# A change to a kernel

A Trainium2 kernel in raw Bass. Each change is traced through the code before it is run; then its result is given, and at the end why.

## The inputs

From the reference program:

~~~python
D_MODEL = 1024
BATCH = 1
SEQ = 512
DEPTH = 2
GRID_W = 64
CTX_LEN = 256
HEAD_DIM = 64
ROPE_BASE = 10000.0
EPS = 1e-6
NEG = -1e30
A_Q_HEADS = D_MODEL // (2 * HEAD_DIM)
A_KV_HEADS = 2
WINDOW = 128
BLOCK = 128
B_DV = 128
B_DK = 64
B_HEADS = D_MODEL // (2 * B_DV)
GATE_RANK = 16
GATE_TAU = 16.0
GLA_CHUNK = 64
C_HEADS = D_MODEL // HEAD_DIM
NA_ROWS = 8
NA_COLS = 16
NA_QCOLS = 16
NA_KCOLS = 32
D_FF = -(-8 * D_MODEL // (3 * 256)) * 256
A_Q = A_Q_HEADS * HEAD_DIM
A_KV = A_KV_HEADS * HEAD_DIM
B_QK = B_HEADS * B_DK
B_V = B_HEADS * B_DV
AB_SIZES = (A_Q, A_KV, A_KV, B_QK, B_QK, B_V, B_V, GATE_RANK, GATE_RANK)
AB_SPLITS = [int(s) for s in np.cumsum(AB_SIZES)[:-1]]
AB_IN = int(sum(AB_SIZES))
AB_OUT = A_Q + B_V
N_EVEN = (DEPTH + 1) // 2
N_ODD = DEPTH // 2
kernel_name = "hybrid_window_gla_natten_dit_block"
_drawn_inputs = setup_inputs
def setup_inputs(seed: int = 0) -> dict:
    key = jax.random.key(seed)
    ks = jax.random.split(key, 24)
    f32 = jnp.float32
    nrm = lambda k, shape, fan_in: jax.random.normal(k, shape, f32) * fan_in ** -0.5
    gain = lambda k, shape: 1.0 + 0.02 * jax.random.normal(k, shape, f32)
    return {
        "x": jax.random.normal(ks[0], (BATCH, SEQ, D_MODEL), f32),
        "c": jax.random.normal(ks[1], (BATCH, D_MODEL), f32),
        "ctx": jax.random.normal(ks[2], (BATCH, CTX_LEN, D_MODEL), f32),
        "c_ctx": jax.random.normal(ks[3], (D_MODEL,), f32),
        "w_mod": 0.5 * nrm(ks[4], (DEPTH, D_MODEL, 6 * D_MODEL), D_MODEL),
        "b_mod": 0.02 * jax.random.normal(ks[5], (DEPTH, 6 * D_MODEL), f32),
        "g_mix_pre": gain(ks[6], (DEPTH, D_MODEL)),
        "g_mix_post": gain(ks[7], (DEPTH, D_MODEL)),
        "g_ffn_pre": gain(ks[8], (DEPTH, D_MODEL)),
        "g_ffn_post": gain(ks[9], (DEPTH, D_MODEL)),
        "w_ffn_in": nrm(ks[10], (DEPTH, D_MODEL, 2 * D_FF), D_MODEL),
        "w_ffn_out": nrm(ks[11], (DEPTH, D_FF, D_MODEL), D_FF),
        "ab_w_in": nrm(ks[12], (N_EVEN, D_MODEL, AB_IN), D_MODEL),
        "ab_w_out": nrm(ks[13], (N_EVEN, AB_OUT, D_MODEL), AB_OUT),
        "a_sink": jax.random.normal(ks[14], (N_EVEN, A_Q_HEADS), f32),
        "gla_gate_f_w": nrm(ks[15], (N_EVEN, GATE_RANK, B_QK), GATE_RANK),
        "gla_gate_f_b": 0.1 * jax.random.normal(ks[16], (N_EVEN, B_QK), f32),
        "gla_gate_b_w": nrm(ks[17], (N_EVEN, GATE_RANK, B_QK), GATE_RANK),
        "gla_gate_b_b": 0.1 * jax.random.normal(ks[18], (N_EVEN, B_QK), f32),
        "gla_norm_g": gain(ks[19], (N_EVEN, B_V)),
        "na_w_in": nrm(ks[20], (N_ODD, D_MODEL, 3 * D_MODEL), D_MODEL),
        "na_w_out": nrm(ks[21], (N_ODD, D_MODEL, D_MODEL), D_MODEL),
        "na_rel_bias": 0.1 * jax.random.normal(ks[22], (N_ODD, C_HEADS, 2 * NA_ROWS - 1, 2 * NA_COLS - 1), f32),
    }
def setup_inputs(seed=0):
    import zlib
    import numpy as np
    out = dict(_drawn_inputs(seed))
    spreads = {}
    factors = {'g_mix_pre': 4.401,
     'g_mix_post': 7.03,
     'g_ffn_pre': 5.18,
     'g_ffn_post': 7.042,
     'a_sink': 64.0,
     'gla_gate_f_b': 5.285,
     'gla_gate_b_b': 6.475,
     'gla_norm_g': 8.0,
     'na_rel_bias': 8.0}
    for name, (base, spread) in spreads.items():
        noise = np.random.default_rng([zlib.crc32(name.encode()), seed]).standard_normal(out[name].shape)
        drawn = base * np.exp(spread * noise) if base else spread * noise
        out[name] = __import__('jax').numpy.asarray(drawn.astype(out[name].dtype))
    for name, factor in factors.items():
        out[name] = (out[name] * factor).astype(out[name].dtype)
    return out
~~~

## The kernel

This version passes the check below. Parts that the changes do not touch are left out, as marked.

~~~python
from contextlib import ExitStack
import numpy as np
import concourse.bass as bass
from concourse import mybir
F32, F32R, BF16 = mybir.dt.float32, mybir.dt.float32r, mybir.dt.bfloat16
ALU, ACT = mybir.AluOpType, mybir.ActivationFunctionType
AX = mybir.AxisListType.X
P = 128
D = 1024
KT = D // P
SEQ, CTX = 512, 256
LT, CT = SEQ // P, CTX // P
NT = LT + CT
# ... lines 14 to 16 left out
FH = FT // 2
AQ, AKV, BQK, BV, RANK = 512, 128, 256, 512, 16
# ... lines 19 to 29 left out
RAW, RING, ACC = 3, 3, 2
BIAS_ROW = 31
BIAS_HEAD = 15 * BIAS_ROW
BIAS_PAD = 16
BIAS_RUN = 7 * BIAS_ROW + 48
L_TILES, C_TILES = list(range(LT)), list(range(LT, NT))
UNIT = 1024
def constants():
# ... lines 38 to 41 left out
    cos, sin = np.zeros((P, SEQ), np.float32), np.zeros((P, SEQ), np.float32)
    for p in range(P):
        a = ang[(p % 64) // 32][p % 16]
        cos[p] = np.cos(a)
        sin[p] = np.sin(a) * (-1.0 if p % 32 < 16 else 1.0)
# ... lines 47 to 57 left out
    tri = np.stack([same & (q <= k), same & (q >= k)], 1).astype(np.float32)
    return {"k_ident": np.eye(P, dtype=np.float32), "k_cos": cos, "k_sin": sin, "k_window": window,
            "k_near": near.reshape(P, LT * 3 * P), "k_tri": tri.reshape(P, 2 * P)}
# ... lines 61 to 67 stand in the diff
        for block, k in w_mod[:n]:
            l, i = divmod(block, 6)
            units.append(("acc", [("tm", 0, D, a["w_mod"][l, k * P:(k + 1) * P, i * D:(i + 1) * D])]))
        del w_mod[:n]
    def fm(w, parts):
        src = w.rearrange("(k p) n -> p k n", p=P)
        units.append(("split", [("fm", at, width, src[:, :, c:c + width]) for at, c, width in parts]))
    def tm(w, k, parts):
        units.append(("split", [("tm", at, width, w[k * P:(k + 1) * P, c:c + width]) for at, c, width in parts]))
    def ffn_in(name, l, js, n_mod=0):
        begin(name)
        for n, j in enumerate(js):
            fm(a["w_ffn_in"][l], [(0, j * P, P)])
            modulations(n_mod if n > 1 else 0)
            fm(a["w_ffn_in"][l], [(0, DFF + j * P, P)])
            modulations(n_mod if n else 0)
    def rows(name, w, ks, n_mod=0):
        begin(name)
# ... lines 86 to 95 stand in the diff
        tm(w, k, [(0, C_AV, AKV), (AKV, C_BV, BV)])
        modulations(int(k >= 2) + int(k >= 6))
# ... lines 98 to 133 left out
def build(nc, a, out):
    units, start = weight_units(a)
# ... lines 136 to 141 left out
    ring_no, in_ring, landed_value, count = [], ([], []), [], {}
    for u, (kind, parts) in enumerate(units):
        acc = kind == "acc"
# ... lines 145 to 151 left out
    def sp(name):
        return kind_no[start[name]]
# ... lines 154 to 158 left out
    with ExitStack() as ctx:
        def sb(name, shape, dt=F32, scope=ctx):
            return scope.enter_context(nc.sbuf_tensor(name, shape, dt))
        x_res = sb("x_res", [P, NT, D])
        h_hi = sb("h_hi", [P, KT, TOK], F32R)
        h_lo = sb("h_lo", [P, KT, TOK], F32R)
        w_raw = sb("w_raw", [P, RAW, UNIT])
# ... lines 166 to 170 left out
            sb("before", [P, D], scope=early)
            bias_m = sb("bias_m", [P, 2, 3 * P], scope=early)
            rel_last = sb("rel_last", [P, 8, BIAS_RUN], scope=early)
        gate_b = sb("gate_b", [P, 2, D])
        xs = sb("xs", [P, 2, D])
        full = sb("full", [P, KT, P])
        junk = sb("junk", [P, D], BF16)
        ident = sb("ident", [P, P])
        ident_b = sb("ident_b", [P, P], BF16)
        window_b = sb("window_b", [P, 2 * P], BF16)
        near_b = sb("near_b", [P, LT, 3 * P], BF16)
        tri = sb("tri", [P, 2, P])
        bias_col = sb("bias_col", [P, 96])
        par_col = sb("par_col", [P, 84])
        c_col = sb("c_col", [P, KT, 2])
# ... lines 186 to 203 left out
            mask_in = sb("mask_in", [P, 2 * P + LT * 3 * P], scope=s0)
# ... lines 205 to 213 left out
                cos = sb("cos", [P, SEQ], scope=s2)
                sin = sb("sin", [P, SEQ], scope=s2)
# ... lines 216 to 234 left out
            mod_acc = sb("mod_acc", [P, 2, D], scope=s1)
            mod_raw = sb("mod_raw", [P, ACC, UNIT], scope=s1)
        with ExitStack() as s1:
            c_q = sb("c_q", [P, KT, SEQ], scope=s1)
            c_k = sb("c_k", [P, KT, TOK], scope=s1)
            c_v = sb("c_v", [P, NT, D], scope=s1)
# ... lines 241 to 243 left out
        PS = ctx.enter_context(nc.psum_tensor("ps", [P, 8, 512], F32))
        def ps(bank, lo, hi, p0=0, p1=P):
            return PS[p0:p1].rearrange("p b n -> p (b n)")[:, bank * 512 + lo:bank * 512 + hi]
        def sem(name):
            return ctx.enter_context(nc.semaphore(name))
        landed = [sem(f"w_landed{i}") for i in range(RAW)]
# ... lines 250 to 255 stand in the diff
        (small_done, par_turned, par_done, c_done) = map(sem, ("small_done", "par_turned", "par_done", "c_done"))
        (mod_copied, mod_turned, mod_done, mod_der) = map(sem, ("mod_copied", "mod_turned", "mod_done", "mod_der"))
        (gb_ready, gb_done) = map(sem, ("gb_ready", "gb_done"))
        (pre_ssq, pre_ms, pre_rs, pre_xs, pre_tr, pre_full, pre_hi, pre_lo) = map(sem, (
            "pre_ssq", "pre_ms", "pre_rs", "pre_xs", "pre_tr", "pre_full", "pre_hi", "pre_lo"))
        (post_y, post_ssq, post_ms, post_rs, post_n, post_x) = map(sem, (
            "post_y", "post_ssq", "post_ms", "post_rs", "post_n", "post_x"))
        (v_act, v_dve, fe_act, fe_dve, rope_m, rope_done, bo_done, fe1_act) = map(sem, (
            "v_act", "v_dve", "fe_act", "fe_dve", "rope_m", "rope_done", "bo_done", "fe1_act"))
        (ff_silu, ff_full, ff_hi, ff_lo, half_done) = map(sem, ("ff_silu", "ff_full", "ff_hi", "ff_lo", "half_done"))
        at_c, at_b = sem("at_c"), sem("at_b")
# ... lines 267 to 279 left out
        for name, tiles in TM:
            tm_base[name] = (n, tiles)
            n += tiles - 1
        PRE = {"mix0": 0, "ffn0L": 6, "ffn0C": 10, "mix1": 12, "ffn1L": 18}
# ... lines 284 to 291 left out
        def wait_tm(eng, name, i, k_units):
            base, tiles = tm_base[name]
            if i == tiles - 1:
# ... lines 295 to 306 stand in the diff
            raw = unit_of_split[u]
            width = sum(w for _, _, w, _ in units[raw][1]) * (KT if units[raw][1][0][0] == "fm" else 1)
            eng.wait_ge(w_hi_done, u + 1)
            if u >= RING:
                eng.wait_ge(w_used, u - RING + 1)
            eng.tensor_tensor(w_lo[:, u % RING, 0:width], w_raw[:, ring_no[raw] % RAW, 0:width],
                              w_hi[:, u % RING, 0:width].bitcast(F32), ALU.subtract).then_inc(low_ready(u)[0], 1)
# ... lines 314 to 346 left out
        def post_add(eng, name, i, t):
            eng.wait_ge(post_n, POST[name] + i + 1)
            eng.tensor_tensor(x_res[:, t, :], x_res[:, t, :], post_place(name, i), ALU.add).then_inc(post_x, 1)
        posts_before = {"mix0": 0, "ffn0L": 4, "ffn0C": 6, "ffn1L": 0}
        PRE_MOD = {"mix0": (0, 0), "ffn0L": (3, 1), "ffn0C": (3, 1), "mix1": (6, 2), "ffn1L": (9, 3)}
# ... lines 352 to 358 stand in the diff
            n_post = posts_before.get(name, 10 if i < LT else 12)
            if n_post:
# ... lines 361 to 363 left out
        def s_cols(layer, a):
            t = STEPS[layer][a][0]
            return (len(local_tiles(t)) + CT) * P
# ... lines 367 to 376 stand in the diff
                src = a[name].rearrange("l (r n) -> (l r) n", n=P)
                n = src.shape[0]
                sync.dma_start(par_rows[at:at + n, 1, :], src).then_inc(par_in, 16)
                at += n
            for src in (a["c"].rearrange("b (r n) -> (b r) n", n=P), a["c_ctx"].rearrange("(r n) -> r n", n=P)):
# ... lines 382 to 391 stand in the diff
                    sync.dma_start(acc_slot(n), parts[0][3]).then_inc(acc_landed[n % ACC], 16)
                    continue
                if n >= RAW:
                    v = in_ring[0][n - RAW]
                    if units[v][0] == "direct":
                        sync.wait_ge(w_direct, kind_no[v] + 1)
# ... lines 398 to 400 left out
                for layout, at, width, src in parts:
                    dst = w_raw[:, n % RAW, :]
                    if layout == "fm":
                        dst = dst.rearrange("p (k n) -> p k n", k=KT)
                        dst = dst[:, :, at:at + width]
# ... lines 406 to 413 left out
        def _(pool):
# ... lines 415 to 418 left out
            def feed(s):
                while fed[0] <= s:
                    if not by_dve[fed[0]]:
                        low_part(pool, fed[0])
                    fed[0] += 1
# ... lines 424 to 435 left out
            for i in range(NT):
                pre("mix0", i)
# ... lines 438 to 444 stand in the diff
            for i in range(LT):
                pre("ffn0L", i)
# ... lines 447 to 460 left out
            feed(sp("qk1") + 1)
            for i in range(CT):
# ... lines 463 to 470 stand in the diff
                run = bass.AP(run.tensor, run.offset,
                              [list(run.ap[0]), [-8, 2 * len(near)], [-BIAS_ROW, 8], [-1, 8]])
                split = lambda x: x.rearrange("p (b r c) -> p b r c", r=8, c=8)
                pool.wait_ge(rel_in, 16 * 32)
                if i == 0:
                    pool.wait_ge(pre_tr, PRE["mix1"] + NT)
                if i >= 2:
                    pool.wait_ge(at_r, STEP0[1] + i - 1)
# ... lines 479 to 485 stand in the diff
                if 0 < i <= LT:
# ... lines 487 to 491 left out
        def _(act):
# ... lines 493 to 499 left out
            def feed(s):
                while fed[0] <= min(s, n_kind["split"] - 1):
                    u = fed[0]
                    raw = unit_of_split[u]
                    width = sum(w for _, _, w, _ in units[raw][1]) * (KT if units[raw][1][0][0] == "fm" else 1)
                    act.wait_ge(landed[ring_no[raw] % RAW], landed_value[raw])
                    if u >= RING:
                        act.wait_ge(w_used, u - RING + 1)
                    act.activation(w_hi[:, u % RING, 0:width], w_raw[:, ring_no[raw] % RAW, 0:width],
                                   ACT.Copy).then_inc(w_hi_done, 1)
                    fed[0] += 1
# ... lines 511 to 514 left out
            def pre_high(name, i, tiles):
                n, t = PRE[name] + i, tiles[i]
                lc, (b, j) = int(t >= LT), PRE_MOD[name]
                act.wait_ge(pre_tr, n + 1)
                free_full(act, name, i)
                act.wait_ge(mod_der, 2 * j + 1)
                act.wait_ge(mod_done, b + 1)
                for k in range(KT // 2):
                    last = act.activation(*turned(name, t, k, n), ACT.Identity, bias=mod_col[:, b, lc, k:k + 1], scale=pre_a[:, j, lc, k:k + 1])
                last.then_inc(pre_half, 1)
                act.wait_ge(pre_half, n + 1)
                act.wait_ge(pre_full, n + 1)
                act.activation(tile_of(h_hi, name, t), full_tile(name, t), ACT.Copy).then_inc(pre_hi, 1)
# ... lines 528 to 536 left out
            def gate_rows(b, n_lc):
                for lc in range(n_lc):
                    act.wait_ge(gb_ready, gb_base[b] + lc + 1)
                    if gb_after[b]:
                        act.wait_ge(post_n, gb_after[b])
                    act.activation(gate_b[:, lc, :], ps(4 + 2 * lc, 0, D), ACT.Copy).then_inc(gb_done, 1)
            def ffn_in(name, n_js, width, hooks=None):
                s, f0 = sp(name), FI[name]
                for j in range(n_js):
                    f = f0 + j
                    feed(s + 2 * j + RING - 1)
                    act.wait_ge(w_used, s + 2 * j + 1)
                    if f >= 2:
# ... lines 550 to 563 stand in the diff
                    a, n = a0 + i, s_cols(layer, i)
# ... lines 565 to 571 left out
                def high(gi):
                    t, grp, _ = steps[8 * gi]
                    act.wait_ge(at_f, g0 + gi + 1)
                    for f in range(4):
                        dst, order = group_out(layer, t, grp, f)
                        last = act.activation(dst(h_hi), order(ps(6 + gi % 2, f * P, (f + 1) * P)), ACT.Copy)
                    last.then_inc(at_hi, 1)
                n_pairs = len(steps) // 2
                for p in range(n_pairs + 4):
# ... lines 581 to 620 stand in the diff
                    dst, fn, scale = b_k[:, i - 8], ACT.Copy, 1.0
                elif i < 14:
                    dst, fn, scale = b_o[:, i - 10], ACT.Silu, 1.0
                else:
                    dst, fn, scale = r_t[0:32], ACT.Copy, 1.0
# ... lines 626 to 632 stand in the diff
                    act.wait_ge(at_lo, n_groups[0])
# ... lines 634 to 639 left out
            for t in range(NT):
                act.wait_ge(gl_cum, t + 1)
                src = ps(6 + t % 2, 0, 512).rearrange("p (m n) -> p m n", m=4)
                act.activation(qg[:, :, t * P:(t + 1) * P], src, ACT.Exp, scale=1.0 / 16).then_inc(gl_eq, 1)
                act.activation(kg[:, :, t * P:(t + 1) * P], src, ACT.Exp, scale=-1.0 / 16).then_inc(gl_ek, 1)
            def gla_high(t):
                act.wait_ge(gl_full, t + 1)
                act.activation(h_hi[:, 4:8, t * P:(t + 1) * P],
                               b_q[:].rearrange("p a n -> p (a n)")[:, 0:512].rearrange("p (h n) -> p h n", h=4),
                               ACT.Copy).then_inc(gl_hi, 1)
            for t in range(NT):
# ... lines 651 to 654 left out
                if t:
# ... lines 656 to 662 stand in the diff
            for i in range(LT):
                pre_square("ffn0L", i, L_TILES, (post_x, POST["out0L"] + i + 1))
# ... lines 665 to 669 left out
            for i in range(CT):
                post_square("out0C", i, KT)
# ... lines 672 to 678 stand in the diff
            hooks = {j: (lambda i=j: (post_square("fo0L", i) if i < LT else None,
                                      pre_square("mix1", i - 1, L_TILES, (post_x, POST["fo0L"] + i)) if i else None))
# ... lines 681 to 689 left out
            for i in range(16):
# ... lines 691 to 697 left out
                if i == KT:
                    act.wait_ge(pre_tr, PRE["mix1"] + NT)
                    for part in range(16):
                        act.dma_start(*rel_load(1, part)).then_inc(rel_in, 16)
                if i < KT:
                    act.activation(c_q[:, i, :], ps(bank, 0, SEQ), ACT.Copy, scale=SCALE).then_inc(fe1_act, 1)
                    if i == 4:
                        for t in C_TILES:
                            pre_high("mix1", t, range(NT))
                else:
# ... lines 708 to 721 stand in the diff
                if 0 < i <= LT:
# ... lines 723 to 732 left out
        def _(dve):
            def pre_scale(name, i, tiles):
                n = PRE[name] + i
                dve.wait_ge(pre_rs, n + 1)
                if n >= 2:
                    dve.wait_ge(pre_tr, n - 1)
                dve.tensor_scalar(xs[:, n % 2, :], x_res[:, tiles[i], :], rs_pre[:, n:n + 1], None,
                                  ALU.mult).then_inc(pre_xs, 1)
# ... lines 741 to 754 left out
            def pre_rest(name, tiles, scaled=0):
                for i in range(scaled, min(2, len(tiles))):
                    pre_scale(name, i, tiles)
                for i in range(len(tiles)):
                    pre_modulate(name, i, tiles)
                    if 2 <= i + 2 < len(tiles):
                        pre_scale(name, i + 2, tiles)
                    pre_low(name, i, tiles)
# ... lines 763 to 775 left out
            def take_half(name, k_units):
                for i in range(LT):
                    wait_tm(dve, name, i, k_units)
                    dve.tensor_copy(y_half[:, i, :], ps(2 * i, 0, D)).then_inc(half_done, 1)
            def add_half(name, short, k_units):
                for i in range(LT):
# ... lines 782 to 806 stand in the diff
                        else:
                            last = dve.scalar_tensor_tensor(acc[:, v, :], w, c_col[:, k, v:v + 1], acc[:, v, :],
                                                            ALU.mult, ALU.add)
                    last.then_inc(w_acc, 1)
                    acc_done[0] += 1
            def modulation(b, bank=7):
                l, i = divmod(b, 6)
                dve.wait_ge(mod_turned, b + 1)
                bias = bias_col[:, b * KT:(b + 1) * KT]
                bias = bass.AP(bias.tensor, bias.offset, [list(bias.ap[0]), [0, 2], [1, KT]])
                dve.tensor_tensor(mod_col[:, b], ps(bank, 0, 2 * KT).rearrange("p (k v) -> p v k", v=2), bias,
                                  ALU.add).then_inc(mod_done, 1)
                if i in (0, 3):
                    return
                which = {1: 0, 2: 0, 4: 1, 5: 1}[i]
                gain = {1: 0, 2: 16, 4: 32, 5: 48}[i] + l * KT
                gain = par_col[:, gain:gain + KT]
                gain = bass.AP(gain.tensor, gain.offset, [list(gain.ap[0]), [0, 2], [1, KT]])
                dve.wait_ge(mod_done, b + 1)
                if i in (1, 4):
                    dve.scalar_tensor_tensor(pre_a[:, 2 * l + which], mod_col[:, b], 1.0, gain, ALU.add,
                                             ALU.mult).then_inc(mod_der, 1)
                else:
                    dve.tensor_tensor(gate_col[:, 2 * l + which], mod_col[:, b], gain, ALU.mult).then_inc(mod_der, 1)
            fed = [0]
            def feed(s):
                while fed[0] <= s:
                    if by_dve[fed[0]]:
                        low_part(dve, fed[0])
                    fed[0] += 1
# ... lines 837 to 858 left out
            def attention(layer):
# ... lines 860 to 914 left out
                def low(gi):
                    t, grp, _ = steps[8 * gi]
                    dve.wait_ge(at_hi, g0 + gi + 1)
                    for f in range(4):
                        dst, order = group_out(layer, t, grp, f)
                        last = dve.tensor_tensor(dst(h_lo), order(ps(6 + gi % 2, f * P, (f + 1) * P)),
# ... lines 921 to 928 left out
                n_pairs = len(steps) // 2
                for p in range(n_pairs + 5):
                    earlier = (lambda: evacuate(2 * p - 2)) if 0 < p <= n_pairs else (lambda: None)
# ... lines 932 to 940 left out
                    if 0 < p <= n_pairs:
# ... lines 942 to 960 stand in the diff
                dve.tensor_copy(a_v[:, t, :], ps(6, t * P, (t + 1) * P)).then_inc(v_dve, 1)
            for i in range(15):
                s = sp("in0") + i
                if i < 6:
                    dst = (a_q[:, i] if i < 4 else a_k[:, i - 4])[:, 0:SEQ]
# ... lines 966 to 988 left out
            for t in range(NT):
# ... lines 990 to 994 left out
                for d in range(2):
                    last = dve.tensor_tensor(qg[:, 2 * d:2 * d + 2, cols], qg[:, 2 * d:2 * d + 2, cols],
# ... lines 997 to 999 left out
                for d in range(2):
                    last = dve.tensor_tensor(kg[:, 2 * d:2 * d + 2, cols], kg[:, 2 * d:2 * d + 2, cols],
# ... lines 1002 to 1027 left out
            def gla_mask(t):
# ... lines 1029 to 1031 left out
                for d in range(2):
                    m = tri[:, d]
                    m = bass.AP(m.tensor, m.offset, [list(m.ap[0]), [0, 2], [1, P]])
                    for b in range(2):
                        last = dve.tensor_tensor(
# ... lines 1037 to 1040 left out
            for t in range(NT):
# ... lines 1042 to 1044 left out
                for b in range(2):
                    last = dve.tensor_tensor(on.rearrange("p (a b n) -> p b a n", a=2, b=2)[:, b],
# ... lines 1047 to 1063 left out
            pre_rest("ffn0L", L_TILES)
            for i in range(CT):
# ... lines 1066 to 1072 stand in the diff
            ffn_in(("fi0L", 1), FH, SEQ, {0: lambda: modulation(8), 5: lambda: modulation(9),
                                          9: lambda: modulation(10)})
# ... lines 1075 to 1114 left out
        def _(pe):
            readers = {}
            def claim(*banks):
                for b in banks:
                    for s, v in readers.pop(b, ()):
                        pe.wait_ge(s, v)
            def read_by(banks, *who):
                for b in banks:
                    readers[b] = who
# ... lines 1124 to 1171 left out
                return not (name == "v0" and c == 0 and i not in (0, 4))
            def h_act(x, k, t):
# ... lines 1174 to 1199 stand in the diff
                                       start=True, stop=True)
                mm.then_inc(mod_turned, 1)
                read_by((7,), (mod_done, b + 1))
            def pre_turn(name, tiles):
                for i in tiles:
                    n = PRE[name] + i
                    b = pre_bank(name, n)
                    claim(b, b + 1)
                    pe.wait_ge(pre_xs, n + 1)
                    for k in range(KT):
                        mm = pe.transpose(ps(b, k * P, (k + 1) * P), xs[:, n % 2, k * P:(k + 1) * P], ident[:])
                    mm.then_inc(pre_tr, 1)
                    read_by((b, b + 1), (pre_full, n + 1), (pre_half, n + 1))
            def gate_rows(j, n_lc):
                pe.wait_ge(mod_der, 2 * j + 2)
                for lc in range(n_lc):
                    claim(4 + 2 * lc, 5 + 2 * lc)
                    for k in range(KT):
                        col = gate_col[:, j, lc, k:k + 1]
                        mm = pe.matmul(ps(4 + 2 * lc, k * P, (k + 1) * P),
                                       bass.AP(col.tensor, col.offset, [list(col.ap[0]), [0, P]]), ident[:],
                                       start=True, stop=True)
                    mm.then_inc(gb_ready, 1)
                    read_by((4 + 2 * lc, 5 + 2 * lc), (gb_done, gb_base[j] + lc + 1))
# ... lines 1224 to 1245 left out
            def ffn_out(name, fi, n_units, tiles, width, base):
                f0 = FI[fi]
                hid = {"hi": hid_hi, "lo": hid_lo}
# ... lines 1249 to 1255 stand in the diff
                    todo = []
                    claim(0, 1, 2, 3)
# ... lines 1258 to 1305 left out
                def values(i):
# ... lines 1307 to 1312 left out
                    for j, u in enumerate(keys):
                        v = a_v[:, u, 64 * (h // 4):64 * (h // 4) + 64] if layer == 0 else \
                            c_v[:, u, (8 * grp + h) * 64:(8 * grp + h + 1) * 64]
                        mm = pe.matmul(ps(bank, h * 64, h * 64 + 64), prob_t[:, i % 2, j * P:(j + 1) * P], v,
# ... lines 1317 to 1320 left out
                def turn_group(gi):
# ... lines 1322 to 1325 left out
                    for f in range(4):
                        mm = pe.transpose(ps(bank, f * P, (f + 1) * P), full[:, 4 * (g % 2) + f, :], ident[:])
                    mm.then_inc(at_f, 1)
                    read_by((bank,), (at_lo, g + 1))
# ... lines 1330 to 1336 stand in the diff
                        turn_group(p // 4 - 1)
                    if 0 < p <= n_pairs:
# ... lines 1339 to 1370 stand in the diff
            for t in range(NT):
                pe.matmul(ps(t, 0, 512), r_t[:, t * P:(t + 1) * P], gw[:], start=True, stop=True).then_inc(gl_z, 1)
                read_by((t,), (gl_la, t + 1))
            for t in range(NT):
                claim(6 + t % 2)
                pe.wait_ge(gl_la, t + 1)
                for m in range(4):
                    mm = pe.matmul(ps(6 + t % 2, m * P, (m + 1) * P), la[:, t, m * P:(m + 1) * P], tri[:, m // 2],
                                   start=True, stop=True)
                mm.then_inc(gl_cum, 1)
# ... lines 1381 to 1453 left out
                read_by((b, b + 1), (post_n, POST["out0L"] + i + 1))
            tm_product("out0C", KT, h_act, C_TILES, two_halves("out0C"), before=lambda i: claim(4 + 2 * i, 5 + 2 * i),
# ... lines 1456 to 1464 stand in the diff
                read_by((2 * i, 2 * i + 1), (half_done, i + 1))
            ffn_in(("fi0L", 1), FH, 0, SEQ, {0: lambda: modulation(8), 5: lambda: modulation(9),
# ... lines 1467 to 1479 left out
            for i in range(16):
# ... lines 1481 to 1484 left out
                else:
                    claim(bank, bank + 1)
                    pe.wait_ge(pre_lo, PRE["mix1"] + NT)
# ... lines 1488 to 1493 left out
            claim(*range(8))
# ... lines 1495 to 1507 stand in the diff
            for i in range(LT):
# ... lines 1509 to 1534 left out
~~~

## The check

Each version is built for the chip and then run in the instruction-level simulator with its race detector on. The run must end, and the outputs must be finite and agree with the reference within bounds. A version can fail by a data race, a semaphore race, a deadlock, NaN or inf, wrong values, a read of memory that it has not written, or a refusal by the build. The simulator fills memory that was never written with NaN and refuses most reads of bytes that still belong to an earlier tile.

## Change 1, to the kernel above

~~~diff
--- before.py
+++ after.py
@@ -61,7 +61,7 @@
 def weight_units(a):
     units = []
     start = {}
-    w_mod = [(block, k) for block in range(2, 12) for k in range(KT)]
+    w_mod = [(block, k) for block in range(1, 12) for k in range(KT)]
     def begin(name):
         start[name] = len(units)
     def modulations(n):
@@ -86,10 +86,9 @@
         for n, k in enumerate(ks):
             tm(w, k, [(0, 0, D)])
             modulations(int(n < n_mod))
-    for block in range(2):
-        begin(("mod", block))
-        for k in range(KT):
-            units.append(("direct", [("tm", 0, D, a["w_mod"][0, k * P:(k + 1) * P, block * D:(block + 1) * D])]))
+    for k in range(KT):
+        units.append(("direct", [("tm", 0, D, a["w_mod"][0, k * P:(k + 1) * P, 0:D])]))
+        modulations(1)
     w = a["ab_w_in"][0]
     begin("v0")
     for k in range(KT):
@@ -250,6 +249,7 @@
         acc_landed = [sem(f"acc_landed{i}") for i in range(ACC)]
         (consts_in, par_in, x_in, gw_zero, gw_in, rel_in, stored) = map(sem, (
             "consts_in", "par_in", "x_in", "gw_zero", "gw_in", "rel_in", "stored"))
+        ident_in, masks_done = sem("ident_in"), sem("masks_done")
         w_lo_dve, w_acc, pre_half = sem("w_lo_dve"), sem("w_acc"), sem("pre_half")
         (w_hi_done, w_lo_done, w_used, w_direct, tm_done) = map(sem, (
             "w_hi_done", "w_lo_done", "w_used", "w_direct", "tm_done"))
@@ -295,12 +295,16 @@
                 eng.wait_ge(w_used, sp(name) + k_units)
             else:
                 eng.wait_ge(tm_done, base + i + 1)
+        def in0_bank(i):
+            return 4 if i == 14 else 2 * (i % 2)
         def qk_bank(i):
             return 6 + i if i < 2 else 2 * (i % 2)
         def low_ready(s):
             return (w_lo_dve if by_dve[s] else w_lo_done), low_no[s] + 1
+        def acc_place(b):
+            return gate_b if b == 1 else xs if b < 6 else mod_acc
         def acc_slot(n):
-            if n < 4 * KT:
+            if n < 5 * KT:
                 return (prob0, prob0_t)[n % ACC][:].rearrange("p a n -> p (a n)")[:, 0:UNIT]
             return mod_raw[:, n % ACC, :]
         def low_part(eng, u):
@@ -352,7 +356,7 @@
         def pre_bank(name, n):
             return {"mix0": 2, "ffn0L": 0}.get(name, 4) + 2 * (n % 2)
         def tm_bank(name, i):
-            return {"out0L": (4, 6, 0, 2), "out0C": (4, 6)}.get(name, (0, 2, 4, 6))[i]
+            return {"out0L": (4, 6, 0, 2), "out0C": (4, 6), "v1C": (4, 6)}.get(name, (0, 2, 4, 6))[i]
         def free_full(eng, name, i):
             if PRE[name] + i:
                 eng.wait_ge(pre_lo, PRE[name] + i)
@@ -367,10 +371,7 @@
         block = ctx.enter_context(nc.Block())
         @block.sync
         def _(sync):
-            for dst, src in ((ident[:], a["k_ident"]), (tri[:].rearrange("p a n -> p (a n)"), a["k_tri"]),
-                             (mask_in[:, 0:2 * P], a["k_window"]), (mask_in[:, 2 * P:], a["k_near"]),
-                             (cos[:], a["k_cos"]), (sin[:], a["k_sin"])):
-                sync.dma_start(dst, src).then_inc(consts_in, 16)
+            sync.dma_start(ident[:], a["k_ident"]).then_inc(ident_in, 16)
             sync.dma_start(par_rows[0:96, 0, :], a["b_mod"].rearrange("l (r n) -> (l r) n", n=P)).then_inc(par_in, 16)
             at = 0
             for name in ("g_mix_pre", "g_mix_post", "g_ffn_pre", "g_ffn_post", "gla_norm_g"):
@@ -382,10 +383,13 @@
                 sync.dma_start(par_rows[at:at + KT, 1, :], src).then_inc(par_in, 16)
                 at += KT
             sync.dma_start(sink[:], a["a_sink"].partition_broadcast(P)).then_inc(par_in, 16)
-            sync.dma_start(x_res[:, 0:LT, :], a["x"][0].rearrange("(t p) d -> p t d", p=P)).then_inc(x_in, 16)
-            sync.dma_start(x_res[:, LT:NT, :], a["ctx"][0].rearrange("(t p) d -> p t d", p=P)).then_inc(x_in, 16)
             for u, (kind, parts) in enumerate(units):
                 n = ring_no[u]
+                if u == start["v0"]:
+                    for dst, src in ((mask_in[:, 0:2 * P], a["k_window"]), (mask_in[:, 2 * P:], a["k_near"]),
+                                     (tri[:].rearrange("p a n -> p (a n)"), a["k_tri"]),
+                                     (cos[:], a["k_cos"]), (sin[:], a["k_sin"])):
+                        sync.dma_start(dst, src).then_inc(consts_in, 16)
                 if kind == "acc":
                     if n >= ACC:
                         sync.wait_ge(w_acc, n - ACC + 1)
@@ -438,7 +442,7 @@
             feed(sp("in0") + 14)
             for t in range(NT):
                 root(gla_ssq[:, t, :], gla_ms[:, t, :], gla_rs[:, t, :], P, t, gl_ssq, gl_ms, gl_rs, 4)
-            feed(sp("out0C") + RING - 1)
+            feed(sp("out0C") + RING - 2)
             for i in range(LT):
                 post("out0L", i)
                 feed(sp("out0C") + i + RING - 2)
@@ -463,8 +467,10 @@
                 post("fo0C", i)
             for i in range(CT):
                 pre("mix1", LT + i)
-            feed(sp("out1L") + 1)
+            feed(sp("v1C") + KT - 1)
             for i, (t, g, h) in enumerate(STEPS[1]):
+                if i == 2:
+                    feed(sp("out1L") + RING - 1)
                 near = local_tiles(t)
                 d0 = near[0] - t + 1
                 run = (rel, rel_last)[g][:, 7 - h, BIAS_RUN - 1 - 16 * d0:BIAS_RUN - 16 * d0]
@@ -479,7 +485,7 @@
                 pool.tensor_tensor(split(bias_m[:, i % 2, 0:len(near) * P]), run,
                                    split(near_b[:, t, d0 * P:(d0 + len(near)) * P]), ALU.add).then_inc(at_b, 1)
             feed(sp("out1L") + 7)
-            feed(sp(("fi1L", 0)) + RING - 1)
+            feed(sp(("fi1L", 0)) + RING - 2)
             for i in range(LT + 2):
                 if i < LT:
                     post("out1L", i)
@@ -550,14 +556,14 @@
                         act.wait_ge(ff_full, f - 1)
                     act.activation(silu_g[:, f % 2, 0:width], ps(2 * (f % 2), 0, width), ACT.Silu)\
                         .then_inc(ff_silu, 1)
-                    feed(s + 2 * j + 2 + RING - 2)
+                    feed(s + 2 * j + RING)
                     act.wait_ge(ff_full, f + 1)
                     act.activation(hid_hi[:, j * width:(j + 1) * width], hid_f[:, f % 2, 0:width], ACT.Copy)\
                         .then_inc(ff_hi, 1)
-                    feed(s + 2 * j + 3 + RING - 2)
+                    feed(s + 2 * j + RING + 1)
                     if hooks and j in hooks:
                         hooks[j]()
-            def attention(layer):
+            def attention(layer, meanwhile):
                 steps, a0, g0 = STEPS[layer], STEP0[layer], GROUP0[layer]
                 prob = (prob0, prob1)[layer]
                 def softmax(i):
@@ -581,40 +587,49 @@
                     if p < n_pairs:
                         softmax(2 * p)
                         softmax(2 * p + 1)
+                    if p == 0:
+                        meanwhile()
                     if p % 4 == 3 and p < n_pairs and layer == 0:
                         act.wait_ge(at_shift, p // 4 + 1)
                         act.activation(sm[:, 1, :], sm[:, 0, :], ACT.Exp).then_inc(at_sink, 1)
                     if p % 4 == 3 and p > 4:
                         high(p // 4 - 1)
+            act.dma_start(x_res[:, 0:LT, :], a["x"][0].rearrange("(t p) d -> p t d", p=P)).then_inc(x_in, 16)
+            act.dma_start(x_res[:, LT:NT, :], a["ctx"][0].rearrange("(t p) d -> p t d", p=P)).then_inc(x_in, 16)
             act.wait_ge(gw_zero, 1)
             act.dma_start(gw[0:RANK, 0:BQK], a["gla_gate_f_w"][0]).then_inc(gw_in, 16)
             act.dma_start(gw[RANK:2 * RANK, BQK:], a["gla_gate_b_w"][0]).then_inc(gw_in, 16)
             act.dma_start(gw[2 * RANK:, 0:BQK], a["gla_gate_f_b"]).then_inc(gw_in, 16)
             act.dma_start(gw[2 * RANK:, BQK:], a["gla_gate_b_b"]).then_inc(gw_in, 16)
-            act.wait_ge(par_done, 2)
+            act.wait_ge(par_done, 1)
             act.activation(c_col[:], par_col[:, 68:84].rearrange("p (v k) -> p k v", v=2), ACT.Silu)\
                 .then_inc(c_done, 1)
-            act.wait_ge(x_in, 32)
-            act.wait_ge(consts_in, 16 * 6)
             for i in range(NT):
                 pre_square("mix0", i, range(NT), (x_in, 32))
-            feed(sp("v0") + RING - 1)
+            act.wait_ge(w_direct, KT)
+            act.activation(full[0:2], ps(0, 0, D, 0, 2).rearrange("p (k n) -> p k n", k=KT), ACT.Copy)\
+                .then_inc(mod_copied, 1)
             for i in range(NT):
                 pre_high("mix0", i, range(NT))
+                if i < RING:
+                    feed(sp("v0") + i)
             feed(sp("in0") + 1)
             for t in range(NT):
                 wait_tm(act, "v0", t, KT)
                 act.activation(b_v[:, t, :], ps(t, 0, BV), ACT.Copy).then_inc(v_act, 1)
-            for i in range(15):
+            def in0_unit(i):
                 s = sp("in0") + i
-                feed(s + RING - 1)
+                feed(s + RING - 2)
                 act.wait_ge(w_used, s + 1)
-                bl, bc = 2 * (i % 2), 2 * (i % 2) + 1
+                bl = in0_bank(i)
+                bc = bl + 1
                 lat, con = ps(bl, 0, SEQ), ps(bc, 0, CTX)
+                if i == 6:
+                    act.wait_ge(masks_done, 1)
                 if i < 6:
                     dst = a_q[:, i] if i < 4 else a_k[:, i - 4]
                     act.activation(dst[:, SEQ:], con, ACT.Copy).then_inc(fe_act, 1)
-                    continue
+                    return
                 if i < 8:
                     dst, fn, scale = b_q[:, i - 6], ACT.Copy, SCALE
                 elif i < 10:
@@ -626,7 +641,10 @@
                     lat, con = ps(bl, 0, SEQ, 96, P), ps(bc, 0, CTX, 96, P)
                 act.activation(dst[:, 0:SEQ], lat, fn, scale=scale)
                 act.activation(dst[:, SEQ:], con, fn, scale=scale).then_inc(fe_act, 1)
-            attention(0)
+            for i in range(14):
+                in0_unit(i)
+            feed(sp("in0") + 14)
+            attention(0, lambda: in0_unit(14))
             for t in range(NT):
                 act.wait_ge(gl_z, t + 1)
                 if t == 0:
@@ -656,7 +674,7 @@
                     gla_high(t - 1)
             gla_high(NT - 1)
             gate_rows(0, 2)
-            feed(sp("out0C") + RING - 1)
+            feed(sp("out0C") + RING - 2)
             for i in range(LT):
                 post_square("out0L", i, KT)
                 feed(sp("out0C") + i + RING - 2)
@@ -672,7 +690,7 @@
             for i in range(CT):
                 pre_square("ffn0C", i, C_TILES, (post_x, POST["out0C"] + i + 1))
             ffn_in(("fi0L", 0), FH, SEQ,
-                   {2: lambda: [pre_high("ffn0C", i, C_TILES) for i in range(CT)], 4: lambda: gate_rows(1, 2)})
+                   {3: lambda: [pre_high("ffn0C", i, C_TILES) for i in range(CT)], 4: lambda: gate_rows(1, 2)})
             feed(sp(("fi0L", 1)) + RING - 1)
             ffn_in(("fi0L", 1), FH, SEQ)
             feed(sp("fi0C") + RING - 1)
@@ -708,14 +726,17 @@
                     act.activation(c_k[:, i - KT, 0:SEQ], ps(bank, 0, SEQ), ACT.Copy)
                     act.activation(c_k[:, i - KT, SEQ:], ps(bank + 1, 0, CTX), ACT.Copy).then_inc(fe1_act, 1)
             gate_rows(2, 1)
-            for name, tiles in (("v1L", L_TILES), ("v1C", C_TILES)):
-                feed(sp(name) + KT + RING - 1)
+            def layer1_values(name, tiles):
                 for i, t in enumerate(tiles):
                     wait_tm(act, name, i, KT)
-                    act.activation(c_v[:, t, :], ps(2 * i, 0, D), ACT.Copy).then_inc(v_act, 1)
-            attention(1)
+                    act.activation(c_v[:, t, :], ps(tm_bank(name, i), 0, D), ACT.Copy).then_inc(v_act, 1)
+                feed(sp(name) + KT + RING - 1)
+            feed(sp("v1C") + 1)
+            layer1_values("v1L", L_TILES)
+            feed(sp("v1C") + 7)
+            attention(1, lambda: layer1_values("v1C", C_TILES))
             feed(sp("out1L") + 7)
-            feed(sp(("fi1L", 0)) + RING - 1)
+            feed(sp(("fi1L", 0)) + RING - 2)
             for i in range(LT + 3):
                 if i < LT:
                     post_square("out1L", i, KT)
@@ -782,25 +803,19 @@
                     wait_tm(dve, name, i, k_units)
                     dve.wait_ge(half_done, LT * (1 + (short == "fo1L")))
                     dve.tensor_tensor(y_half[:, i, :], y_half[:, i, :], ps(2 * i, 0, D), ALU.add).then_inc(post_y, 1)
-            def modulation_rows(b):
-                dve.wait_ge(w_direct, KT * (b + 1))
-                if b:
-                    dve.wait_ge(mod_turned, b)
-                dve.tensor_copy(gate_b[0:2, 0, :], ps(4, 0, D, 0, 2)).then_inc(mod_copied, 1)
-                modulation(b, 6)
             acc_done = [0]
             def accumulate(s):
                 while acc_done[0] < len(acc_unit) and acc_after[acc_done[0]] <= s + 1:
                     n = acc_done[0]
-                    b, k = 2 + n // KT, n % KT
-                    acc, w = (xs if b < 6 else mod_acc), acc_slot(n)
+                    b, k = 1 + n // KT, n % KT
+                    acc, w = acc_place(b), acc_slot(n)
                     dve.wait_ge(acc_landed[n % ACC], landed_value[acc_unit[n]])
-                    if k == 0 and b > 2:
+                    if k:
+                        dve.wait_ge(w_acc, n)
+                    elif b > 1:
                         dve.wait_ge(mod_turned, b)
-                    elif k == 0:
+                    if k == 0 and b == 2:
                         dve.wait_ge(pre_tr, NT)
-                    else:
-                        dve.wait_ge(w_acc, n)
                     for v in range(2):
                         if k == 0:
                             last = dve.tensor_scalar(acc[:, v, :], w, c_col[:, k, v:v + 1], None, ALU.mult)
@@ -942,19 +957,23 @@
                         evacuate(2 * p - 1)
             dve.memset(r_t[32:33, :], 1.0)
             dve.memset(gw[:], 0.0).then_inc(gw_zero, 1)
-            dve.wait_ge(consts_in, 16 * 6)
+            dve.wait_ge(ident_in, 16)
             dve.tensor_copy(ident_b[:], ident[:])
-            dve.tensor_copy(window_b[:], mask_in[:, 0:2 * P])
-            dve.tensor_copy(near_b[:].rearrange("p t n -> p (t n)"), mask_in[:, 2 * P:]).then_inc(par_done, 1)
             dve.wait_ge(par_in, 16 * 9)
             dve.tensor_scalar(nsink[:], sink[:], -1.0, None, ALU.mult)
             dve.wait_ge(par_turned, 2)
             dve.tensor_copy(bias_col[:], ps(6, 0, 96))
             dve.tensor_copy(par_col[:], ps(7, 0, 84)).then_inc(par_done, 1)
-            dve.wait_ge(par_done, 2)
-            modulation_rows(0)
-            modulation_rows(1)
-            pre_rest("mix0", range(NT))
+            dve.wait_ge(par_done, 1)
+            pre_scale("mix0", 0, range(NT))
+            pre_scale("mix0", 1, range(NT))
+            accumulate(-1)
+            modulation(0, 6)
+            modulation(1)
+            pre_rest("mix0", range(NT), scaled=2)
+            dve.wait_ge(consts_in, 16 * 5)
+            dve.tensor_copy(window_b[:], mask_in[:, 0:2 * P])
+            dve.tensor_copy(near_b[:].rearrange("p t n -> p (t n)"), mask_in[:, 2 * P:]).then_inc(masks_done, 1)
             accumulate(sp("v0") + KT - 1)
             wait_tm(dve, "v0", NT - 1, KT)
             for t in range(NT):
@@ -1066,7 +1085,7 @@
                 post_norm("out0C", i, LT + i, KT)
             for i in range(CT):
                 pre_scale("ffn0C", i, C_TILES)
-            ffn_in(("fi0L", 0), FH, SEQ, {2: lambda: pre_rest("ffn0C", C_TILES, scaled=2),
+            ffn_in(("fi0L", 0), FH, SEQ, {3: lambda: pre_rest("ffn0C", C_TILES, scaled=2),
                                           5: lambda: modulation(6), 9: lambda: modulation(7)})
             accumulate(sp(("fo0L", 0)) + FH - 1)
             take_half(("fo0L", 0), FH)
@@ -1174,26 +1193,27 @@
                 return (h_hi if x == "hi" else h_lo)[:, k, t * P:(t + 1) * P]
             def two_halves(name):
                 return lambda i: [(ps(tm_bank(name, i) + n, 0, 512), 512 * n, 512) for n in range(2)]
-            def modulation_rows(b):
-                claim(4, 5)
-                u0 = start[("mod", b)]
+            def modulation_rows():
+                claim(0, 1)
                 for k in range(KT):
-                    pe.wait_ge(landed[ring_no[u0 + k] % RAW], landed_value[u0 + k])
+                    pe.wait_ge(landed[ring_no[2 * k] % RAW], landed_value[2 * k])
                     for n in range(2):
-                        mm = pe.matmul(ps(4 + n, 0, 512, 0, 2), c_col[:, k, :],
-                                       w_raw[:, ring_no[u0 + k] % RAW, n * 512:(n + 1) * 512], start=k == 0, stop=k == KT - 1)
+                        mm = pe.matmul(ps(n, 0, 512, 0, 2), c_col[:, k, :],
+                                       w_raw[:, ring_no[2 * k] % RAW, n * 512:(n + 1) * 512], start=k == 0,
+                                       stop=k == KT - 1)
                     mm.then_inc(w_direct, 1)
-                read_by((4, 5), (mod_copied, b + 1))
+                read_by((0, 1), (mod_copied, 1))
+            def turn_rows():
                 claim(6)
-                pe.wait_ge(mod_copied, b + 1)
+                pe.wait_ge(mod_copied, 1)
                 for k in range(KT):
-                    mm = pe.transpose(ps(6, 2 * k, 2 * k + 2), gate_b[0:2, 0, k * P:(k + 1) * P], ident[0:2, 0:2])
+                    mm = pe.transpose(ps(6, 2 * k, 2 * k + 2), full[0:2, k, :], ident[0:2, 0:2])
                 mm.then_inc(mod_turned, 1)
-                read_by((6,), (mod_done, b + 1))
+                read_by((6,), (mod_done, 1))
             def modulation(b):
-                acc = xs if b < 6 else mod_acc
+                acc = acc_place(b)
                 claim(7)
-                pe.wait_ge(w_acc, KT * (b - 1))
+                pe.wait_ge(w_acc, KT * b)
                 for k in range(KT):
                     for v in range(2):
                         mm = pe.matmul(ps(7, 2 * k + v, 2 * k + v + 1), acc[:, v, k * P:(k + 1) * P], one_col[:],
@@ -1249,7 +1269,7 @@
                 tm_product(name, n_units,
                            lambda x, k, t: hid[x][:, k * width + (t - base) * P:k * width + (t - base + 1) * P],
                            tiles, two_halves(name), ready=lambda k: pe.wait_ge(ff_lo, f0 + k + 1))
-            def attention(layer):
+            def attention(layer, start):
                 steps, a0, g0 = STEPS[layer], STEP0[layer], GROUP0[layer]
                 prob, prob_t = ((prob0, prob0_t), (prob1, prob1_t))[layer]
                 def scores(pair, between):
@@ -1330,7 +1350,10 @@
                 n_pairs = len(steps) // 2
                 for p in range(n_pairs + 4):
                     earlier = (lambda: turn(2 * p - 2)) if 0 < p <= n_pairs else (lambda: None)
-                    scores(p, earlier) if p < n_pairs else earlier()
+                    if p == 0:
+                        start(lambda: scores(0, earlier))
+                    else:
+                        scores(p, earlier) if p < n_pairs else earlier()
                     if 1 < p <= n_pairs + 1:
                         values(2 * p - 3)
                     if p % 4 == 3 and p > 4:
@@ -1339,32 +1362,38 @@
                         turn(2 * p - 1)
                         values(2 * p - 2)
             pe.wait_ge(par_in, 16 * 9)
-            pe.wait_ge(consts_in, 16 * 6)
+            pe.wait_ge(ident_in, 16)
             pe.transpose(ps(6, 0, 96), par_rows[0:96, 0, :], ident[0:96, 0:96]).then_inc(par_turned, 1)
             pe.transpose(ps(7, 0, 84), par_rows[0:84, 1, :], ident[0:84, 0:84]).then_inc(par_turned, 1)
-            read_by((6, 7), (par_done, 2))
+            read_by((6, 7), (par_done, 1))
             pe.wait_ge(c_done, 1)
-            modulation_rows(0)
-            modulation_rows(1)
-            pre_turn("mix0", range(NT))
-            pe.wait_ge(pre_lo, NT)
-            claim(*range(8))
+            modulation_rows()
+            pre_turn("mix0", [0, 1])
+            turn_rows()
+            modulation(1)
+            def next_tile(i):
+                if i + 2 < NT:
+                    pre_turn("mix0", [i + 2])
+                pe.wait_ge(pre_lo, i + 1)
+                claim(*(i, 6, 7) if i == 0 else (i,))
             tm_product("v0", KT, h_act, range(NT),
-                       lambda i: [(ps(6, i * P, (i + 1) * P), 0, AKV), (ps(i, 0, BV), AKV, BV)])
+                       lambda i: [(ps(6, i * P, (i + 1) * P), 0, AKV), (ps(i, 0, BV), AKV, BV)], lead=RING,
+                       before=next_tile)
             for t in range(NT):
                 read_by((t,), (v_act, t + 1))
             read_by((6, 7), (v_dve, NT))
-            for i in range(15):
-                bl = 2 * (i % 2)
+            def in0_unit(i):
+                bl = in0_bank(i)
                 claim(bl, bl + 1)
                 fm_unit(sp("in0") + i, [(ps(bl, 0, SEQ), 0, SEQ), (ps(bl + 1, 0, CTX), SEQ, CTX)])
                 read_by((bl, bl + 1), (fe_act, i + 1), *([(fe_dve, i + 1)] if i < 6 else []))
+            for i in range(14):
+                in0_unit(i)
                 if i in (0, 6, 10):
                     modulation({0: 2, 6: 3, 10: 4}[i])
             pe.wait_ge(rope_done, 6)
-            pe.wait_ge(fe_act, 15)
-            claim(*range(8))
-            attention(0)
+            pe.wait_ge(masks_done, 1)
+            attention(0, lambda first: (first(), in0_unit(14)))
             modulation(5)
             pe.wait_ge(gw_in, 64)
             claim(*range(8))
@@ -1456,9 +1485,8 @@
                        after=lambda k: pre_turn("ffn0L", [k - 4]) if k >= 4 else None)
             for i in range(CT):
                 read_by((4 + 2 * i, 5 + 2 * i), (post_n, POST["out0C"] + i + 1))
-            pe.wait_ge(pre_lo, PRE["ffn0L"] + LT)
-            ffn_in(("fi0L", 0), FH, 0, SEQ, {2: lambda: pre_turn("ffn0C", range(CT)), 4: lambda: gate_rows(1, 2),
-                    5: lambda: modulation(6), 9: lambda: modulation(7)})
+            ffn_in(("fi0L", 0), FH, 0, SEQ, {3: lambda: pre_turn("ffn0C", range(CT)), 4: lambda: gate_rows(1, 2),
+                    5: lambda: modulation(6), 9: lambda: modulation(7)}, "ffn0L")
             claim(*range(8))
             ffn_out(("fo0L", 0), ("fi0L", 0), FH, L_TILES, SEQ, 0)
             for i in range(LT):
@@ -1495,13 +1523,14 @@
             tm_product("v1L", KT, h_act, L_TILES, two_halves("v1L"))
             for i in range(LT):
                 read_by((2 * i, 2 * i + 1), (v_act, NT + i + 1))
-            claim(0, 1, 2, 3)
-            tm_product("v1C", KT, h_act, C_TILES, two_halves("v1C"))
-            for i in range(CT):
-                read_by((2 * i, 2 * i + 1), (v_act, NT + LT + i + 1))
             pe.wait_ge(fe1_act, 16)
-            claim(*range(8))
-            attention(1)
+            def context_values(first_scores):
+                claim(4, 5, 6, 7)
+                tm_product("v1C", KT, h_act, C_TILES, two_halves("v1C"),
+                           after=lambda k: first_scores() if k == 5 else None)
+                for i in range(CT):
+                    read_by((4 + 2 * i, 5 + 2 * i), (v_act, NT + LT + i + 1))
+            attention(1, context_values)
             claim(*range(8))
             pe.wait_ge(at_lo, n_groups[0] + n_groups[1])
             tm_product("out1L", KT, h_act, L_TILES, two_halves("out1L"))
~~~

### Trace

1. Hunks in order:
 - `w_mod` starts at block 1. The head becomes eight direct units alternating with eight acc units.
 - New semaphores `ident_in`, `masks_done`.
 - `in0_bank` (14 goes to bank 4), `acc_place` (block 1 in `gate_b`), `acc_slot` limit 40, and `v1C` banks (4, 6).
 - Sync loads `ident` first and the other constants at `start["v0"]`. ACT loads x.
 - Pool feeds shortened, with `out1L` fed at step 2.
 - ACT: feeds rewritten, `meanwhile` added, block-0 rows copied to `full[0:2]`, unit 14 and v1C moved into attention.
 - DVE: `accumulate(-1)` early, masks later, ffn0C hook moved 2 to 3.
 - PE: rows in banks 0 and 1, `next_tile`, `start` callback, claims removed.

2. Unit numbering. Direct k is unit 2k and acc k is unit 2k+1, so `start["v0"]` is 16. `landed[ring_no[2 * k] % RAW]` names the right unit. The 80 later acc units keep their places, now n = 8..87. Block is `1 + n // KT`: n=0 gives 1, n=39 gives 5, n=40 gives 6, where `mod_acc` and `mod_raw` begin, as before.

3. Does the start deadlock? Acc n=2 waits `w_acc` 1, and direct k=3 stands behind it. DVE reaches `accumulate(-1)` after `pre_scale` 0 and 1, which need `pre_rs` 2, hence the ACT squares. These precede ACT's `wait_ge(w_direct, KT)` and need `x_in` 32, which ACT itself issues. The last acc, n=7, waits `w_acc` 6. The chain runs out; no cycle.

4. DVE reads `c_col` in `accumulate(-1)` without waiting on `c_done`. ACT writes `c_col` before its first `pre_square`. `pre_ssq` leads through Pool's root to `pre_rs`, which `pre_scale` waits on. ScalarE is strict FIFO in the Trainium skill's PSUM page, so that later signal covers the write.

5. Block 0: ACT copies `ps(0, 0, D, 0, 2)` to `full[0:2]`, a PSUM read legal for ACT. PE waits `mod_copied` 1 and transposes into bank 6, after `claim(6)` meets `par_done` 1. Could `full` be overwritten first? DVE's `pre_modulate` comes after `modulation(0, 6)`, which waits `mod_turned` 1. ACT's `pre_high` waits `mod_done` 1. Both follow the transpose.

6. Block 1: PE waits `w_acc` 8, reads `gate_b`, and writes bank 7. `mod_turned` becomes 2, then `mod_done` 2 and `mod_der` 1, which `pre_high` needs. Block 2 writes `xs` only after `mod_turned` 2 and `pre_tr` 6. `one_col`'s writer is left out.

7. v0 with `next_tile`. `pre_bank` gives banks 2,3 for even tiles and 4,5 for odd.
 - i=0: turn 2 (banks 2,3), `pre_lo` 1, claims 0, 6, 7 (`mod_copied`, `mod_done` 1 and 2).
 - i=1: turn 3 in banks 4,5; output bank 1.
 - i=2: turn 4 in banks 2,3, then `claim(2)` waits `pre_full` 5 and `pre_half` 5. DVE reaches modulate 4 after modulate 3, whose turn is done.
 - i=3: turn 5 in 4,5; output bank 3, still guarded by `pre_full` 5.
 - i=4 and i=5: banks 4, 5 after `pre_full` 6.
 No turn lands on a started output bank.

8. Six groups share banks 6 and 7 while `lead=RING` presumably takes three units per tile first (body left out). Would a later tile's start clear an earlier partial sum? The printed `return not (name == "v0" and c == 0 and i not in (0, 4))` leaves starts only for tile 0 (bank 6) and tile 4 (bank 7, columns 512 up). Tiles 1 to 3 find clear bits and overwrite. By the skill's `has_written` rule the sums survive.

9. Ring against lead: splits 0..2 have raw numbers 8, 9, 10 and wait `w_direct` 6, 7, 8. ACT feeds them between `pre_high` 0..2. Acc n=10 waits `w_acc` 9, given only after `pre_rest`, but it stands behind split 4, so the lead units are not blocked. Old DVE fed nothing before v0's end, so v0's low parts are Pool's, after `pre`.

10. Constants: five loads make 80. DVE copies the masks after that wait, and `tri`, `cos`, `sin` readers follow it or `masks_done`. ACT waits `masks_done` before unit 6 writes `b_q`. The layout that aliases `mask_in` is left out. `prob0` as a slot from the start coexisted with `cos` before; its relation to `par_rows` cannot be read.

11. Unit 14. PE issues scores(0), then the unit in banks 4,5. ACT has fed in0+14 before attention, needing only in0 unit 12 used. ACT drains it after softmax 0 and 1. The removed `fe_act` 15 wait covered `a_q`/`a_k`: unit 7's claim of banks 2,3 already waits `fe_act` 6. `r_t` is read after `claim(*range(8))`. `a_v` is covered by `modulation(2)` claiming bank 7, whose reader is `v_dve` 6. The rest of DVE's 15-trip loop is left out.

12. v1C. ACT's `feed(sp("v1C") + 7)` waits for v1C units 0..4 used; PE uses these before issuing scores at k=5. Pool's feed has the same bound, v1C+7, and its first bias follows. Softmax 0 and 1 run, then ACT drains v1C from banks 4..7 by `tm_bank`, matching `two_halves`.
 Are `c_v` context rows ordered before `values`? The full claim has gone. The readers of banks 4..7 carry `v_act` 11 and 12, and the values bank claim (lines left out) would meet them. `high` and `turn_group` use 6 and 7, consistent with that.

13. Remaining places. Layer 1 `out1L` feed on Pool comes at i=2, whose first two biases are already issued; ACT reaches `out1L`+2 after v1C. FFN feeds `s + 2 * j + RING` equal the old numbers. The ffn0C hook moved to 3 on ACT, DVE and PE alike. The PE `pre_lo` wait becomes the argument `"ffn0L"`, whose handling is left out.

14. No printed line yields a fault. The riskiest access is v0's output in banks 2 to 5 while tiles are still being turned there, closed by `read_by((b, b + 1), (pre_full, n + 1), (pre_half, n + 1))` with `claim(i)`. Unseen DVE feeds and buffer aliasing leave some risk of a deadlock or race. The forecast is that the version will pass.

Verdict before the run: it passes the check (chance of passing: 74 in 100).

### Result

The version passed the check.

## Why change 1 passed

A near version deadlocked:

~~~text
DeadlockException: Deadlock detected!
simulate(): machine quiescent with 41 timeline(s) still parked — deadlock:
  core 0 I-13875: parked on SemWait { wait: SyncWait { sync_type: semaphore, id: 118, ant_name: Some("w_lo_done"), wait_mode: sem_ge_imm, wait_value: Some(108), wait_reg: None }, receive_overhead_ns: 29 }
  core 0 I-13
~~~

From that version to this one:

~~~diff
--- before.py
+++ after.py
@@ -468,4 +468,5 @@
             for i in range(CT):
                 pre("mix1", LT + i)
+            feed(sp("v1C") + KT - 1)
             for i, (t, g, h) in enumerate(STEPS[1]):
                 if i == 2:
~~~

The change could most easily have broken at Pool's entry to layer 1. It removes `feed(sp("out1L") + 1)` and moves the `out1L` feed to `if i == 2:`. `feed(sp("v1C") + KT - 1)` keeps this right.

The near version lacks that line, so the last printed qk1 feed on Pool is `feed(sp("qk1") + 1)`. At i = 0 Pool then stops at `pool.wait_ge(rel_in, 16 * 32)`. ACT issues `rel_load(1, part)` only at `if i == KT:` in its sixteen-trip loop, after earlier qk1 units have drained. PE needs the low parts for those units, and Pool makes the ones not `by_dve`. The parked `w_lo_done` wait for 108 is likely PE's, on one of them. The message names neither the engine nor Pool's `rel_in` wait, and the mapping of 108 is not printed. The rule comes from the code: Pool is in order, and its work must not stand behind a wait that needs that work.

The added feed cannot block itself. Its last unit made on Pool, v1L+7, waits `w_used` for v1L units 0 to 4, which PE uses before it starts v1C. ACT makes the high parts with `feed(sp("v1C") + 1)` before attention. The old kernel was protected by `feed(sp("out1L") + 1)`.

On a chip. No chip run of this version is shown, and a pass in the simulator leaves that open.

The trace in hindsight. The forecast was right, but the deciding danger was only half closed. Step 12 checked that Pool's feed ends at the unit ACT's does and that "its first bias follows"; it never asked what the feed must precede, namely the `rel_in` wait. Step 14 named the v0 banks as riskiest.

Step 11 is false in "needing only in0 unit 12 used": the wait is for in0+14-3+1 = in0+12, so units 0 to 11, the last being unit 11.

Steps 6, 8, 10, 11, 12 and 13 touched left-out lines: the `one_col` writer, the `tm_product` body, the aliasing of `mask_in` and `par_rows`, DVE's 15-trip loop, the claim in `values`, and the `"ffn0L"` argument. The pass settles these doubts for the checker's run only.

To carry over. When an engine's early feed is shortened or moved into a loop, list each wait between the old and new place and check that whoever meets it does not itself need the work postponed.
